# A change to a kernel

A Trainium2 kernel in raw Bass. Each change is traced through the code before it is run; then its result is given, and at the end why.

## The inputs

From the reference program:

~~~python
D_MODEL = 1024
BATCH = 1
SEQ = 256
DEPTH = 2
HEAD_DIM = 64
NA_HEADS = 8
DIFF_HEADS = 4
GQA_Q_HEADS = 8
GQA_KV_HEADS = 2
BRANCH_WIDTH = 512
N_BRANCHES = 3
D_FF = 2816
GRID_W = 64
NA_WIN_ROWS = 8
NA_WIN_COLS = 16
WINDOW = 128
BLOCK = 128
T5_BUCKETS = 32
T5_MAX_DIST = 128
T5_HEADS = DIFF_HEADS + GQA_Q_HEADS
NEG_INF = -1e30
EPS = 1e-6
PROJ_SPLITS = (
    NA_HEADS * HEAD_DIM, NA_HEADS * HEAD_DIM, NA_HEADS * HEAD_DIM,
    DIFF_HEADS * 2 * HEAD_DIM, DIFF_HEADS * 2 * HEAD_DIM, DIFF_HEADS * 2 * HEAD_DIM,
    GQA_Q_HEADS * HEAD_DIM, GQA_KV_HEADS * HEAD_DIM, GQA_KV_HEADS * HEAD_DIM,
)
W_IN_COLS = sum(PROJ_SPLITS)
PROJ_OFFSETS = tuple(sum(PROJ_SPLITS[:i + 1]) for i in range(len(PROJ_SPLITS) - 1))
DEPTH_2 = 1
CTX_LEN = 256
ATTN_HEADS = 8
ATTN_KV_HEADS = 2
GQA_GROUP = ATTN_HEADS // ATTN_KV_HEADS
RET_HEADS = 4
RET_QK_DIM = 64
RET_V_DIM = 128
ATTN_WIDTH = ATTN_HEADS * HEAD_DIM
RET_WIDTH = RET_HEADS * RET_V_DIM
PROJ_DIM = sum(PROJ_SIZES)
def setup_inputs(seed=0):
    out = dict(first_inputs(seed))
    for name, value in second_inputs(seed + 1).items():
        if name != "x":
            out[name + "_2"] = value
    return out
def setup_inputs(seed=0):
    import zlib
    import numpy as np
    out = dict(_drawn_inputs(seed))
    spreads = {}
    factors = {'b_gate': 8.0,
     'na_rpb': 3.671,
     'diff_subln_g': 3.543,
     'gqa_sink': 8.0,
     'b_ada_2': 5.007,
     'norm1_g_2': 3.627,
     'attn_q_norm_2': 8.0,
     'attn_k_norm_2': 8.0,
     'ret_gn_g_2': 5.542,
     'ret_gn_b_2': 8.0,
     'norm2_g_2': 3.077,
     'moe_b_grp_2': 8.0,
     'moe_b_exp_2': 7.673}
    for name, (base, spread) in spreads.items():
        noise = np.random.default_rng([zlib.crc32(name.encode()), seed]).standard_normal(out[name].shape)
        drawn = base * np.exp(spread * noise) if base else spread * noise
        out[name] = jnp.asarray(drawn.astype(out[name].dtype))
    for name, factor in factors.items():
        out[name] = (out[name] * factor).astype(out[name].dtype)
    return out
~~~

## The kernel

This version passes the check below. Parts that the changes do not touch are left out, as marked.

~~~python
import math
from contextlib import ExitStack
import numpy as np
import concourse.bass as bass
from concourse import mybir
ALU = mybir.AluOpType
ACT = mybir.ActivationFunctionType
F32 = mybir.dt.float32
FR = mybir.dt.float32r
U32 = mybir.dt.uint32
I32 = mybir.dt.int32
AX = mybir.AxisListType
P = 128
T = 256
TT = T // P
D = 1024
KD = D // P
DEPTH = 2
FF_BLOCKS = 2816 // 256
BR = 3
HD = 64
NA_H, DIFF_H, GQA_H = 8, 4, 8
NEG = -1e30
EPS = 1e-6
NA_ROWS = 7
NA_RUN = 5 * P + 64
# ... lines 27 to 29 left out
SLOTS = 64
QUAD = 4
BLOCKS = -(-((T * TOP_K + EXPERTS * (SLOTS - 1)) // SLOTS) // QUAD) * QUAD
COMMON = EXPERTS
# ... lines 34 to 38 left out
PIECE = 1024
WORK = 4
CONST = {}
# ... lines 42 to 50 left out
VEC = {}
# ... lines 52 to 60 left out
        at, n = CONST[name]
# ... lines 62 to 70 left out
    row, col = (t // 64).astype(np.float32), (t % 64).astype(np.float32)
# ... lines 72 to 91 left out
    first = np.array([8, 12, 16, 23, 32, 46, 64, 91])
# ... lines 93 to 101 left out
ADA_UNITS = 24
# ... lines 103 to 108 stand in the diff
        plan.extend([(kind, key, c, 0), (kind, key, c, 1)])
    def ffn(key):
        for b in range(FF_BLOCKS + 1):
            if b < FF_BLOCKS:
                add("ffn_gate", key, b)
                add("ffn_up", key, b)
            if b:
                add("ffn_down", key, b - 1)
# ... lines 117 to 133 left out
        for kind in ("moe_gate", "moe_up", "moe_down"):
# ... lines 135 to 137 left out
class Due:
    def __init__(self):
        self.seen = {}
    def __call__(self, sem, n=1):
        self.seen[id(sem)] = self.seen.get(id(sem), 0) + n
        return self.seen[id(sem)]
# ... lines 144 to 148 left out
    def step(self, k=1):
        self.n += k
        return self.n - 1
def build(nc, I, out):
    ctx = ExitStack()
    with ctx:
        def sb(name, shape, dt=F32):
            return ctx.enter_context(nc.sbuf_tensor(name, shape, dt))
        def ev(name):
            return ctx.enter_context(nc.semaphore(name))
        ps = ctx.enter_context(nc.psum_tensor("ps", [P, 8, 512], F32))
# ... lines 160 to 164 left out
        xT = sb("xT", [P, KD, T])
# ... lines 166 to 171 stand in the diff
        eps = sb("eps", [P, 1])
# ... lines 173 to 181 left out
        bgh = sb("bgh", [P, 48])
# ... lines 183 to 204 left out
        hl = sb("hl", [P, KD, T], FR)
        def zone(*wanted):
            with ExitStack() as place_of:
                return [place_of.enter_context(nc.sbuf_tensor(*w)) for w in wanted]
        V, QK, yT, gT, Z, T5, S, PT, hh = zone(
            ("V", [P, TT, 1152], F32), ("QK", [P, 22, T], F32), ("yT", [P, 12, T], F32), ("gT", [P, 16, T], F32),
# ... lines 211 to 217 stand in the diff
        h2h, h2l, XT, Sel, Sel_a, SelW, SelW_a, SelT, sgE, hidE, hidT, yS, \
            place, slot, blocks, scan, first, ring_zone = zone(
# ... lines 220 to 225 left out
            ("ring_zone", [P, RING - RING_OVER, PIECE], F32))
# ... lines 227 to 233 stand in the diff
        padt = PT[:, 0, 256:384]
        lamrow = S[:, 0, :]
        lamprod = S[:, 1, 0:256]
        t5row = S[0:12, 2, :]
        bucket = S[0:32, 3, :]
        ada_row = PT[:, 1, :].rearrange("p (a n) -> p a n", a=2)
        cT, hcT = gT[:, 0:8, :], gT[:, 8:16, :]
        Dm = gT[:, :, :].rearrange("p (h k) t -> p h k t", h=4)
# ... lines 242 to 249 left out
        def const(name, rows=P):
            at, n = CONST[name]
            return C[0:rows, at:at + n]
        def col(name, k=0):
            return vec[:, VEC[name][0] + k:VEC[name][0] + k + 1]
# ... lines 255 to 257 left out
        ident, anti = const("ident"), const("anti")
        na_scr = nc.dram_tensor("na_scr", (DEPTH * NA_H * NA_ROWS, P), F32, kind="Internal").ap()
        t5_scr = nc.dram_tensor("t5_scr", (12, 512), F32, kind="Internal").ap()
# ... lines 261 to 265 left out
        high_ready = ev("high_ready")
# ... lines 267 to 275 stand in the diff
        x_tiles = ev("x_tiles")
        sq_ready = ev("squares_ready")
        rms = ev("rms_ready")
        h_ready = ev("normed_ready")
        sg_ready = ev("silu_ready")
# ... lines 281 to 283 left out
        gate_ready = ev("tanh_ready")
# ... lines 285 to 292 left out
        pad_load = ev("pad_load")
        scr = ev("scratch_written")
        r_load = ev("shifted_load")
        t5r = ev("t5_rows_ready")
# ... lines 297 to 307 left out
        last_ready = ev("last_results_ready")
# ... lines 309 to 315 stand in the diff
        split_no = {i: n for n, i in enumerate(split_at)}
# ... lines 317 to 325 left out
        def may_split(n, used, free=0):
# ... lines 327 to 351 left out
        def _(sp):
# ... lines 353 to 383 left out
            spread(rb[:, 4:36], I["moe_b_exp_2"], 32)
# ... lines 385 to 398 stand in the diff
                    kind, key, c, half = plan[i]
                    if kind == "ffn_gate" and half == 0 and ada_unit(*key, c) is not None:
                        load_ada(ada_unit(*key, c))
                    if i == moe_at:
                        sp.wait_ge(pair_used, len(split_at))
# ... lines 404 to 414 left out
                    sp.dma_start(tile.rearrange("p (k n) -> p k n", k=src.shape[1]), src).then_inc(loaded, 16)
                    if plan[i] == ("w_in2", 0, 0, 0):
                        sp.dma_start(moe_const[:, :], I["consts"][:, CONST_MOE:]).then_inc(moe_load, 16)
                    if plan[i] == ("ffn_gate", (1, 1), 3, 0):
                        sp.dma_start(ctok, I["ctx_2"][0].rearrange("(a p) n -> p a n", p=P)).then_inc(cload, 16)
            stream(0, RAW)
            sp.wait_ge(pad_ready, due(pad_ready))
            for l in range(DEPTH):
                for h in range(NA_H):
                    at = (l * NA_H + h) * NA_ROWS
                    sp.dma_start(padt[at:at + NA_ROWS, 48:79], I["na_rpb"][l, h, 4:11, :]).then_inc(pad_load, 16)
            stream(RAW, moe_at)
            sp.wait_ge(table_ready, 1)
            stream(moe_at, rest_at)
            with sp.If(sp.value_load(expert_of[0:1, 63:64], min_val=0, max_val=BLOCKS) > COMMON):
                stream(rest_at, len(plan))
            for j in range(4):
                sp.wait_ge(otile, due(otile))
# ... lines 433 to 437 left out
        def _(pe):
# ... lines 439 to 441 left out
            def mm(o, lhsT, rhs, start, stop, then=None, **kw):
                ins = nc.tensor.matmul(o, lhsT, rhs, start=start, stop=stop, skip_group_check=True, **kw)
                if then is not None:
                    ins.then_inc(then, 1)
                elif st["pairs"]:
                    ins.then_inc(pair_used, st["pairs"])
                    st["pairs"] = 0
                elif st["ada"]:
                    ins.then_inc(ada_used, st["ada"])
                    st["ada"] = 0
                elif st["plain"]:
                    ins.then_inc(plain_used, st["plain"])
                    st["plain"] = 0
                return ins
# ... lines 456 to 459 left out
            def begin():
                if turns.n >= WORK:
                    pe.wait_ge(work_free, turns.n - WORK + 1)
                return ps[:, turns.bank(), :]
            def dve_did(n):
                pe.wait_ge(work_free, n + 1)
            def take(kind):
                i = st["taken"]
                assert plan[i][0] == kind, (plan[i], kind)
                st["taken"] += 1
                if i in split_no:
                    n = split_no[i]
                    pe.wait_ge(low_ready, n + 1)
                    return split_place(n)[0:2]
                tile, loaded, count = piece_place(i)
                pe.wait_ge(loaded, count)
                return tile
# ... lines 477 to 482 left out
            def h_at(k, a=0, n=T):
                return hh[:, k, a:a + n], hl[:, k, a:a + n]
# ... lines 485 to 495 stand in the diff
            def ada_columns(u):
                dve_did(ada_turn[u])
                bank = begin()
                for f in range(2):
# ... lines 500 to 505 stand in the diff
                    if k % 2 == 0:
                        pe.wait_ge(sq_ready, due(sq_ready))
                    mm(bank[:, 0:T], ones[:, :], mT[:, k, :], k == 0, k == KD - 1,
                       then=work_ready if k == KD - 1 else None)
                turns.step()
            def two_tiles(kind, bank, h_wait=False, then=None):
# ... lines 512 to 521 left out
            def ffn(l, i):
                for b in range(FF_BLOCKS + 1):
# ... lines 524 to 535 stand in the diff
                        for f in range(2):
                            w = take("ffn_down")
                            hid = at((hid_h[:, c % 2, :], hid_l[:, c % 2, :]), f * T, T)
                            for n in range(KD):
# ... lines 540 to 546 stand in the diff
            bank = begin()
            nc.tensor.transpose(bank[:, 0:VEC_A], vrow[0:VEC_A, 0, :], ident[0:VEC_A, 0:VEC_A])
            nc.tensor.transpose(bank[:, 128:128 + VEC_B], vrow[0:VEC_B, 1, :],
                                               ident[0:VEC_B, 0:VEC_B]).then_inc(work_ready, 1)
            turns.step()
            pe.wait_ge(xload, due(xload, 16))
            for b in range(4):
# ... lines 554 to 559 left out
                ins.then_inc(work_ready, 1)
                turns.step()
            bank = begin()
            mm(bank[0:12, 0:512], table[:, :], bucket, True, True, then=work_ready)
# ... lines 564 to 586 stand in the diff
                    if c not in (4, 5, 10, 11, 14):
                        two_tiles("w_in", bank, h_wait=c == 0, then=work_ready)
                    else:
                        for half in range(2):
                            w = take("w_in")
                            for j in range(4):
# ... lines 593 to 597 left out
                                for tt in range(TT):
                                    mm3(bank[:, v0 + tt * n:v0 + (tt + 1) * n], h_at(k, tt * P, P),
                                        at(w, j * 256 + 256 - n, n), k == 0 and tt == 0 and c != 14, end,
# ... lines 601 to 606 stand in the diff
                    if s < 24:
                        branch, i = s // 8, s % 8
# ... lines 609 to 618 left out
                        for q in range(TT):
                            mm(bank[:, q * T:(q + 1) * T], QK[base:base + 64, qt_, q * P:(q + 1) * P],
                               QK[base:base + 64, kt_, :], True, True, then=work_ready if q else None)
# ... lines 622 to 628 stand in the diff
                                last = i % 2 == 1 and j == 3
# ... lines 630 to 684 left out
                for c in range(4):
                    for half in range(2):
                        w = take("w_o")
                        for f in range(2):
                            for j in range(4):
                                k = 4 * half + j
                                if c == 0 and f == 0:
# ... lines 692 to 700 stand in the diff
            for b in range(4):
# ... lines 702 to 947 left out
        def _(act):
# ... lines 949 to 951 left out
            def look():
                act.wait_ge(work_ready, turns.n + 1)
                return ps[:, turns.bank(), :]
            def halves(free=0):
                while may_split(st["split"], st["used"], free):
                    n = st["split"]
                    i = split_at[n]
                    act.wait_ge(raw_loaded[i % RAW], 16 * (i // RAW + 1))
                    high, _, before = split_place(n)
                    if before >= 0:
                        act.wait_ge(pair_used, before + 1)
                    nc.scalar.activation(high, W[:, i % RAW, :], ACT.Copy).then_inc(high_ready, 1)
                    st["split"] += 1
# ... lines 965 to 976 stand in the diff
                else:
                    bank = look()
                if rs_free:
# ... lines 980 to 998 stand in the diff
                used(2)
            def load_na_bias(l):
                for half in range(2):
# ... lines 1002 to 1016 stand in the diff
            act.wait_ge(act_setup, due(act_setup))
            nc.scalar.activation(lf[:, :], dect[:, :], ACT.Ln, bias=1.0).then_inc(act_setup, 1)
            turns.step()
            act.wait_ge(work_free, 1)
            nc.scalar.activation(sc_[:, :, 0], cols("c"), ACT.Silu)
            nc.scalar.activation(sc_[:, :, 1], cols("c_ctx"), ACT.Silu).then_inc(act_setup, 1)
# ... lines 1023 to 1042 stand in the diff
                        b = s % 4
                        used(1)
                        act.wait_ge(smax, due(smax))
                        if s >= 16:
                            h = s - 16
                            for q in range(TT):
                                nc.scalar.activation(es[:, b, q:q + 1], sink[:, l * 8 + h:l * 8 + h + 1], ACT.Exp,
                                                     bias=nm[:, b, q:q + 1])
                        for q in range(TT):
                            ins = nc.scalar.activation(S[:, b, q * T:(q + 1) * T], S[:, b, q * T:(q + 1) * T], ACT.Exp,
# ... lines 1053 to 1064 stand in the diff
                    u = s - 1
# ... lines 1066 to 1070 left out
                    if s == 18:
                        act.wait_ge(work_free, turns.n)
                        nc.scalar.activation(QK[:, 0:4, :], yT[:, 4:8, :], ACT.Square).then_inc(sq_ready, 1)
                        for j in range(2):
                            bank = look()
# ... lines 1076 to 1086 stand in the diff
            norm(cT, rs_free=turns.n)
            def evac_wait(n):
                act.wait_ge(work_free, n + 1)
# ... lines 1090 to 1177 left out
        def _(dve):
# ... lines 1179 to 1182 left out
            def take():
                dve.wait_ge(work_ready, turns.n + 1)
                return ps[:, turns.bank(), :]
            def give(ins):
                ins.then_inc(work_free, 1)
                return turns.step()
            def given():
                dve.wait_ge(work_free, turns.n)
            def link(ins):
                ins.then_inc(order, 1)
                dve.wait_ge(order, due(order))
            def rests(free=0):
                while may_split(st["split"], st["used"], free):
                    n = st["split"]
                    i = split_at[n]
                    dve.wait_ge(high_ready, n + 1)
                    high, low, _ = split_place(n)
                    v.tensor_tensor(low, W[:, i % RAW, :], high.bitcast(F32), ALU.subtract).then_inc(low_ready, 1)
                    st["split"] += 1
# ... lines 1202 to 1221 stand in the diff
                    v.reciprocal(rstd[:, :], rs[:, :]).then_inc(last_norm, 1)
                    dve.wait_ge(last_norm, 1)
                else:
                    take()
                    dve.wait_ge(rms, due(rms))
# ... lines 1227 to 1240 left out
            def residual(scale, waited=False):
                if not waited:
                    dve.wait_ge(acc_ready, due(acc_ready))
                for b in range(4):
                    x2 = flat(xT[:, 2 * b:2 * b + 2, :])
                    if scale is None or isinstance(scale, float):
                        v.scalar_tensor_tensor(out=x2, in0=ps[:, b, :], scalar=scale, in1=x2,
                                                           op0=ALU.mult, op1=ALU.add).then_inc(x_tiles, 1)
                    else:
                        for f in range(2):
                            k = 2 * b + f
                            ins = v.scalar_tensor_tensor(out=xT[:, k, :], in0=ps[:, b, f * T:(f + 1) * T],
                                                         scalar=scale(k), in1=xT[:, k, :],
                                                         op0=ALU.mult, op1=ALU.add)
                        ins.then_inc(x_tiles, 1)
# ... lines 1256 to 1258 left out
            def ada_columns(u):
                bank = take()
# ... lines 1261 to 1283 stand in the diff
                used(2)
            v.memset(sc_[:, :, :], 0.0)
            link(v.memset(padt, 0.0))
            v.memset(eps[:, :], EPS).then_inc(pad_ready, 1)
# ... lines 1288 to 1308 left out
            for b in range(4):
# ... lines 1310 to 1312 left out
                v.tensor_copy(rt[:, 0, b:b + 1], eps[:, :]).then_inc(x_tiles, 1)
            bank = take()
# ... lines 1315 to 1320 stand in the diff
            v.tensor_scalar(dect[:, :], lf[:, :], -1.0, None, ALU.mult)
            for l in range(DEPTH):
                link(v.tensor_tensor(neglam[:, l:l + 1], lamt[:, 4 + 2 * l + 1:4 + 2 * l + 2],
                                     lamt[:, 4 + 2 * l:4 + 2 * l + 1], ALU.subtract))
# ... lines 1325 to 1365 stand in the diff
                            v.tensor_scalar(nm[:, b, :], mx[:, b, :], sink[:, l * 8 + i:l * 8 + i + 1], -1.0,
# ... lines 1367 to 1399 left out
                    if s == 18:
                        for j in range(2):
# ... lines 1402 to 1406 left out
                            for h in (2 * j, 2 * j + 1):
                                v.scalar_tensor_tensor(
                                    out=yT[:, 4 + h, :], in0=yT[:, 4 + h, :], scalar=subg[:, l:l + 1],
# ... lines 1410 to 1415 stand in the diff
                        link(v.reciprocal(rc[:, b, :], sm[:, b, :]))
# ... lines 1417 to 1429 left out
                        if s % 2 == 1:
# ... lines 1431 to 1440 stand in the diff
                give(v.reciprocal(rstd[:, :], rs[:, :]))
# ... lines 1442 to 1721 left out
            residual(lambda k: MOD[:, 40 + k, 0:1], waited=True)
            norm(xT, hT, lambda k: col("final2", k), last=True)
            for j in range(4):
                tt, q = j // 2, j % 2
                dve.wait_ge(last_ready, j + 2)
# ... lines 1727 to 1733 stand in the diff
          "ret_decay_fwd_2", "ret_decay_bwd_2", "ret_gn_g_2", "ret_gn_b_2", "w_out_2", "norm2_g_2", "moe_w_grp_2",
# ... lines 1735 to 1750 left out
~~~

## The check

Each version is built for the chip and then run in the instruction-level simulator with its race detector on. The run must end, and the outputs must be finite and agree with the reference within bounds. A version can fail by a data race, a semaphore race, a deadlock, NaN or inf, wrong values, a read of memory that it has not written, or a refusal by the build. The simulator fills memory that was never written with NaN and refuses most reads of bytes that still belong to an earlier tile.

## Change 1, to the kernel above

~~~diff
--- before.py
+++ after.py
@@ -103,6 +103,12 @@
 ADA_PER_FFN = 6
 def ada_unit(l, i, b):
     return (2 * l + i) * ADA_PER_FFN + b // 2 if b % 2 == 0 else None
+def bias_tables(l, i, b):
+    if i or not 1 <= b < FF_BLOCKS:
+        return []
+    tables = [("t5", h) for h in range(12)] + [("na", h) for h in range(NA_H)]
+    at = 2 * (b - 1)
+    return [t for t in tables[at:at + 2] if l == 0 or t[0] == "na"]
 def stream_plan():
     plan = []
     def add(kind, key, c):
@@ -166,6 +172,7 @@
         mT = sb("mT", [P, KD, T])
         rs = sb("rs", [P, T])
         rstd = sb("rstd", [P, T])
+        rstd_of = sb("rstd_of", [P, TT])
         C = sb("C", [P, CONST_KEPT])
         ones = sb("ones", [P, P])
         vec = sb("vec", [P, 256])
@@ -211,7 +218,7 @@
             ("Z", [P, NA_H, 6 * 64], F32), ("T5", [P, 12, 3 * P], F32), ("S", [P, 4, 2 * T], F32),
             ("PT", [P, 2, 2 * T], F32), ("hh", [P, KD, T], FR))
         _, R5, ada_w = zone(("V_and_QK", [P, TT * 1152 + 22 * T], F32), ("R5", [P, 12, 3 * P], F32),
-                            ("ada_w", [P, 4, PIECE], F32))
+                            ("ada_w", [P, 2, PIECE], F32))
         R5 = R5[:, :, :]
         hid_h, hid_l = zone(("hid_h", [P, 2, 2 * T], FR), ("hid_l", [P, 2, 2 * T], FR))
         hT = zone(("gap", [P, ZONE // 4], F32), ("hT", [P, KD, T], F32))[1]
@@ -227,7 +234,7 @@
         flat = lambda a: a.rearrange("p a b -> p (a b)")
         sg, hid_f = S[:, 0:2, :], S[:, 2:4, :]
         R = flat(QK[:, :, :]).rearrange("p (h n) -> p h n", h=NA_H)
-        xtok = flat(hT[:, :, :]).rearrange("p (a n) -> p a n", a=TT)
+        xtok = flat(mT[:, :, :]).rearrange("p (a n) -> p a n", a=TT)
         ctok = flat(yT[:, 0:8, :]).rearrange("p (a n) -> p a n", a=TT)
         otok = flat(mT[:, :, :]).rearrange("p (a n) -> p a n", a=TT)
         vrow = PT[:, 0, 0:256].rearrange("p (a n) -> p a n", a=2)
@@ -267,9 +274,13 @@
         low_ready = ev("low_ready")
         pair_used = ev("pair_used")
         plain_used = ev("plain_used")
-        norm_f = ev("norm_ready")
         norm_h = ev("norm_high_ready")
         gate_done = ev("gate_done")
+        gate_scaled = ev("gate_scaled")
+        sum_ready = ev("sum_of_squares_ready")
+        part_ready = ev("partial_sums_ready")
+        rstd_ready = ev("norm_factor_ready")
+        turned_ready = ev("norm_factor_turned")
         work_ready = ev("work_ready")
         work_free = ev("work_free")
         acc_ready = ev("acc_ready")
@@ -309,7 +320,7 @@
         last_norm = ev("last_norm_factor_ready")
         otile = ev("out_tile_ready")
         stored = ev("out_stored")
-        ada_loaded = [ev(f"ada_loaded{i}") for i in range(2)]
+        ada_loaded = ev("ada_loaded")
         ada_used = ev("ada_used")
         plan = stream_plan()
         split_at = [i for i, piece in enumerate(plan) if piece[0] in SPLIT]
@@ -385,14 +396,14 @@
             sp.dma_start(WR[:, :, 0:4], I["moe_w_grp_2"][0].rearrange("(k p) n -> p k n", p=P)).then_inc(loads, 16)
             sp.dma_start(WR[:, :, 4:36], I["moe_w_exp_2"][0].rearrange("(k p) n -> p k n", p=P)).then_inc(loads, 16)
             def load_ada(u):
-                if u >= 2:
-                    sp.wait_ge(ada_used, u - 1)
+                if u >= 1:
+                    sp.wait_ge(ada_used, u)
                 if u in (ADA_PER_FFN, 3 * ADA_PER_FFN):
                     sp.wait_ge(m_ready, KD * (u // (2 * ADA_PER_FFN) + 1))
                 w = I["w_ada_2"][0].rearrange("(k p) n -> p k n", p=P)
                 for half in range(2):
-                    sp.dma_start(ada_w[:, u % 2 * 2 + half, :].rearrange("p (k n) -> p k n", k=4),
-                                 w[:, 4 * half:4 * half + 4, u * 256:(u + 1) * 256]).then_inc(ada_loaded[u % 2], 16)
+                    sp.dma_start(ada_w[:, half, :].rearrange("p (k n) -> p k n", k=4),
+                                 w[:, 4 * half:4 * half + 4, u * 256:(u + 1) * 256]).then_inc(ada_loaded, 16)
             def stream(first, last):
                 expert = {}
                 for i in range(first, last):
@@ -485,11 +496,11 @@
             ada_turn = {}
             def ada_rows(u):
                 bank = begin()
-                pe.wait_ge(ada_loaded[u % 2], 32 * (u // 2 + 1))
+                pe.wait_ge(ada_loaded, 32 * (u + 1))
                 for half in range(2):
                     for j in range(4):
                         mm(bank[32 * j:32 * j + 32, 0:256], sc_[:, 4 * half + j, :],
-                           ada_w[:, u % 2 * 2 + half, j * 256:(j + 1) * 256], half == 0, half == 1,
+                           ada_w[:, half, j * 256:(j + 1) * 256], half == 0, half == 1,
                            then=work_ready if half and j == 3 else None)
                 st["ada"] += 1
                 ada_turn[u] = turns.step()
@@ -500,6 +511,33 @@
                     mm(bank[:, 2 * f:2 * f + 2], ada_row[:, u % 2, f * P:(f + 1) * P], const("ada_sum"),
                        f == 0, f == 1, then=work_ready if f else None)
                 turns.step()
+            def squares_by_strip():
+                for k in range(KD):
+                    if k % 2 == 0:
+                        pe.wait_ge(sq_ready, due(sq_ready))
+                    at = k % 4 * 32
+                    mm(ps[at:at + 32, 0, 0:T], ones[:, 0:32], mT[:, k, :], k < 4, k >= 4,
+                       then=sum_ready if k == KD - 1 else None)
+            def squares_of_strips():
+                pe.wait_ge(part_ready, due(part_ready))
+                mm(ps[:, 1, 0:T], ones[:, :], rs[:, :], True, True, then=sum_ready)
+            def turn_factor():
+                pe.wait_ge(rstd_ready, due(rstd_ready))
+                for tt in range(TT):
+                    mm(ps[:, 0, tt:tt + 1], rstd[0:1, tt * P:(tt + 1) * P], ones[0:1, 0:1], tt == 0, tt == 1,
+                       then=turned_ready if tt else None)
+            def bias(l, i, b):
+                for kind, h in bias_tables(l, i, b):
+                    if h == 0 and (l, kind) != (0, "na"):
+                        pe.wait_ge(r_load, due(r_load, 32 if l else 48))
+                    bank = begin()
+                    if kind == "t5":
+                        mm(bank[:, 0:384], anti, R5[:, h, :], True, True, then=work_ready)
+                    else:
+                        src = R[:, h, 0:640].rearrange("p (a n) -> p a n", n=P)[:, :, 0:64]
+                        mm(bank[:, 0:320], anti, src, True, True)
+                        mm(bank[:, 320:384], anti, R[:, h, 640:704], True, True, then=work_ready)
+                    turns.step()
             def norm():
                 bank = begin()
                 for k in range(KD):
@@ -524,12 +562,17 @@
                     if b < FF_BLOCKS:
                         two_tiles("ffn_gate", begin(), h_wait=b == 0, then=work_ready)
                         turns.step()
+                        if b == 0:
+                            squares_by_strip()
                         two_tiles("ffn_up", begin(), then=work_ready)
                         turns.step()
+                        if b == 0:
+                            squares_of_strips()
                     if b % 2 == 0:
                         ada_rows(ada_unit(l, i, b))
                     else:
                         ada_columns(ada_unit(l, i, b - 1))
+                    bias(l, i, b)
                     if b:
                         c = b - 1
                         pe.wait_ge(hid_ready, due(hid_ready))
@@ -540,7 +583,7 @@
                                 end = c == FF_BLOCKS - 1 and f == 1
                                 mm3(ps[:, n // 2, (n % 2) * T:(n % 2 + 1) * T], at(w, n * P), hid,
                                     c == 0 and f == 0 and n % 2 == 0, end,
-                                    then=acc_ready if end and n == KD - 1 else None)
+                                    then=acc_ready if end and n % 2 == 1 else None)
                             done_pair()
             pe.wait_ge(loads, LOADED)
             pe.wait_ge(setup, due(setup))
@@ -564,23 +607,7 @@
             turns.step()
             pe.wait_ge(act_setup, due(act_setup, 3))
             for l in range(DEPTH):
-                norm()
                 ffn(l, 0)
-                norm()
-                if l == 0:
-                    pe.wait_ge(r_load, due(r_load, 16 + 32))
-                    for h in range(12):
-                        bank = begin()
-                        mm(bank[:, 0:384], anti, R5[:, h, :], True, True, then=work_ready)
-                        turns.step()
-                else:
-                    pe.wait_ge(r_load, due(r_load, 32))
-                for h in range(NA_H):
-                    bank = begin()
-                    src = R[:, h, 0:640].rearrange("p (a n) -> p a n", n=P)[:, :, 0:64]
-                    mm(bank[:, 0:320], anti, src, True, True)
-                    mm(bank[:, 320:384], anti, R[:, h, 640:704], True, True, then=work_ready)
-                    turns.step()
                 proj = {}
                 for c in range(15):
                     bank = begin()
@@ -601,6 +628,12 @@
                                         then=work_ready if end and tt else None)
                             done_pair()
                     proj[c] = turns.step()
+                    if c == 0:
+                        squares_by_strip()
+                    if c == 1:
+                        squares_of_strips()
+                    if c == 2:
+                        turn_factor()
                 t_idx, pv_idx = {}, {}
                 chunk = {}
                 for s in range(36):
@@ -622,7 +655,7 @@
                         turns.step()
                         m = l * 12 + s // 2
                         if i % 2 == 0 and s >= 4:
-                            pe.wait_ge(gate_ready, m - 1)
+                            pe.wait_ge(gate_scaled, m - 1)
                         w = take("w_gate")
                         for f in range(2):
                             for j in range(4):
@@ -692,9 +725,8 @@
                                     pe.wait_ge(m_ready, due(m_ready))
                                 mm(ps[:, c, f * T:(f + 1) * T], w[:, j * 256 + f * P:j * 256 + (f + 1) * P],
                                    mT[:, k, :], half + f + j == 0, k == KD - 1,
-                                   then=acc_ready if c == 3 and f and k == KD - 1 else None)
+                                   then=acc_ready if f and k == KD - 1 else None)
                         done_plain()
-                norm()
                 ffn(l, 1)
             norm()
             pe.wait_ge(cload, due(cload, 16))
@@ -965,12 +997,27 @@
             def used(n):
                 st["used"] += n
                 halves()
-            def norm(src, split=False, last=False, rs_free=0):
+            def round_and_square(gain, early=False):
+                for b in range(4):
+                    act.wait_ge(x_tiles, due(x_tiles))
+                    for k in (2 * b, 2 * b + 1):
+                        nc.scalar.activation(hh[:, k, :], xT[:, k, :], ACT.Copy, scale=gain(k)).then_inc(norm_h, 1)
+                if early:
+                    halves(free=2)
+                for b in range(4):
+                    nc.scalar.activation(mT[:, 2 * b:2 * b + 2, :], xT[:, 2 * b:2 * b + 2, :], ACT.Square)\
+                        .then_inc(sq_ready, 1)
+            def strips_out():
+                act.wait_ge(sum_ready, due(sum_ready))
+                nc.scalar.activation(rs[:, :], ps[:, 0, 0:T], ACT.Copy).then_inc(part_ready, 1)
+            def root():
+                act.wait_ge(sum_ready, due(sum_ready))
+                nc.scalar.activation(rs[:, :], ps[:, 1, 0:T], ACT.Sqrt, bias=eps[:, :], scale=1.0 / (32 * D))\
+                    .then_inc(rms, 1)
+            def norm(src, last=False, rs_free=0):
                 for b in range(4):
                     act.wait_ge(x_tiles, due(x_tiles))
                     nc.scalar.activation(mT[:, 2 * b:2 * b + 2, :], src[:, 2 * b:2 * b + 2, :], ACT.Square).then_inc(sq_ready, 1)
-                if split:
-                    halves(free=2)
                 if last:
                     act.wait_ge(last_ready, 1)
                     bank = ps[:, WORK, :]
@@ -980,19 +1027,19 @@
                     act.wait_ge(work_free, rs_free)
                 nc.scalar.activation(rs[:, :], bank[:, 0:T], ACT.Sqrt, bias=eps[:, :], scale=1.0 / D).then_inc(rms, 1)
                 turns.step()
-            def round_norm():
-                for k in range(KD):
-                    act.wait_ge(norm_f, due(norm_f))
-                    nc.scalar.activation(hh[:, k, :], mT[:, k, :], ACT.Copy).then_inc(norm_h, 1)
-            def ffn():
+            def ffn(l, i):
                 for b in range(FF_BLOCKS):
                     used(2)
-                    bank = look()
-                    nc.scalar.activation(sg[:, b % 2, :], bank, ACT.Silu).then_inc(sg_ready, 1)
+                    if b == 0:
+                        used(2)
+                        strips_out()
+                        root()
+                    act.wait_ge(work_free, turns.n + 1)
+                    nc.scalar.activation(sg[:, b % 2, :], sg[:, b % 2, :], ACT.Silu).then_inc(sg_ready, 1)
                     turns.step()
-                    used(2)
-                    turns.step()
-                    turns.step()
+                    if b:
+                        used(2)
+                    turns.step(2 + len(bias_tables(l, i, b)))
                     if b:
                         used(2)
                 turns.step()
@@ -1002,15 +1049,6 @@
                     first = (l * NA_H * NA_ROWS + half) * P
                     src = bass.AP(tensor=na_scr.tensor, offset=first, ap=[[1, 64], [NA_ROWS * P, NA_H], [1, NA_RUN]])
                     act.dma_start(R[half * 64:half * 64 + 64, :, :], src).then_inc(r_load, 16)
-            def store_bias_rows():
-                act.wait_ge(pad_load, due(pad_load, 16 * DEPTH * NA_H))
-                act.dma_start(na_scr, padt[0:DEPTH * NA_H * NA_ROWS, :]).then_inc(scr, 16)
-                act.wait_ge(t5r, due(t5r))
-                act.dma_start(t5_scr, t5row).then_inc(scr, 16)
-                act.wait_ge(scr, due(scr, 32))
-                src = bass.AP(tensor=t5_scr.tensor, offset=0, ap=[[1, P], [512, 12], [1, 3 * P]])
-                act.dma_start(R5, src).then_inc(r_load, 16)
-                load_na_bias(0)
             act.wait_ge(setup, due(setup, 2))
             nc.scalar.activation(lamt[:, 4:8], lamt[:, 0:4], ACT.Exp)
             nc.scalar.activation(dect[:, :], dect[:, :], ACT.Exp).then_inc(act_setup, 1)
@@ -1023,20 +1061,17 @@
             turns.step(4)
             turns.step()
             for l in range(DEPTH):
-                norm(xT, split=True)
-                round_norm()
-                if l == 0:
-                    store_bias_rows()
-                ffn()
-                norm(xT, split=True)
-                round_norm()
-                if l == 0:
-                    turns.step(12)
-                turns.step(NA_H)
+                round_and_square(lambda k: col("norm_g", l * 24 + k), early=l == 0)
+                ffn(l, 0)
+                round_and_square(lambda k: col("norm_g", l * 24 + 8 + k))
                 for c in range(15):
                     used(2)
                     act.wait_ge(work_ready, turns.n + 1)
                     turns.step()
+                    if c == 0:
+                        strips_out()
+                    if c == 1:
+                        root()
                 for s in range(36):
                     if s < 24:
                         turns.step()
@@ -1053,12 +1088,12 @@
                                                        bias=nm[:, b, q:q + 1], accum_out=sm[:, b, q:q + 1])
                         ins.then_inc(exps, 1)
                         if s % 2 == 1:
-                            act.wait_ge(gate_done, due(gate_done))
+                            act.wait_ge(gate_scaled, due(gate_scaled))
                             for f in range(2):
                                 t = s - 1 + f
-                                ins = nc.scalar.activation(
-                                    gT[:, (t // 8 % 2) * 8 + t % 8, :], ps[:, (l * 12 + s // 2) % 2, f * T:(f + 1) * T],
-                                    ACT.Tanh, bias=bgh[:, l * 24 + t:l * 24 + t + 1], scale=0.5)
+                                g = gT[:, (t // 8 % 2) * 8 + t % 8, :]
+                                ins = nc.scalar.activation(g, g, ACT.Tanh, bias=bgh[:, l * 24 + t:l * 24 + t + 1],
+                                                           scale=0.5)
                             ins.then_inc(gate_ready, 1)
                     if 0 <= s - 12 < 24:
                         turns.step()
@@ -1076,11 +1111,10 @@
                             nc.scalar.activation(QK[:, 4 + 2 * j:6 + 2 * j, :], bank[:, 0:512], ACT.Sqrt,
                                                          bias=eps[:, :], scale=1.0 / P).then_inc(rms, 1)
                             turns.step()
-                norm(xT, split=True)
+                round_and_square(lambda k: col("norm_g", l * 24 + 16 + k))
                 if l + 1 < DEPTH:
                     load_na_bias(l + 1)
-                round_norm()
-                ffn()
+                ffn(l, 1)
             norm(xT)
             turns.step(4)
             norm(xT)
@@ -1202,20 +1236,34 @@
             def used(n):
                 st["used"] += n
                 rests()
-            def split_norm(gain):
-                rests(free=2)
-                take()
+            def low(k, gain):
+                dve.wait_ge(norm_h, due(norm_h))
+                v.scalar_tensor_tensor(out=hl[:, k, :], in0=xT[:, k, :], scalar=gain(k), in1=hh[:, k, :].bitcast(F32),
+                                       op0=ALU.mult, op1=ALU.subtract).then_inc(h_ready, 1)
+            def update(b, scale):
+                dve.wait_ge(acc_ready, due(acc_ready))
+                x2 = flat(xT[:, 2 * b:2 * b + 2, :])
+                v.scalar_tensor_tensor(out=x2, in0=ps[:, b, :], scalar=scale, in1=x2,
+                                       op0=ALU.mult, op1=ALU.add).then_inc(x_tiles, 1)
+            def update_and_split(scale, gain):
+                update(0, scale)
+                update(1, scale)
+                low(0, gain)
+                low(1, gain)
+                update(2, scale)
+                low(2, gain)
+                low(3, gain)
+                update(3, scale)
+                for k in range(4, KD):
+                    low(k, gain)
+            def norm_factor():
                 dve.wait_ge(rms, due(rms))
-                give(v.reciprocal(rstd[:, :], rs[:, :]))
-                given()
-                for k in range(KD + 1):
-                    if k < KD:
-                        v.scalar_tensor_tensor(out=mT[:, k, :], in0=xT[:, k, :], scalar=gain(k), in1=rstd[:, :],
-                                               op0=ALU.mult, op1=ALU.mult).then_inc(norm_f, 1)
-                    if k:
-                        dve.wait_ge(norm_h, due(norm_h))
-                        v.tensor_tensor(hl[:, k - 1, :], mT[:, k - 1, :], hh[:, k - 1, :].bitcast(F32),
-                                        ALU.subtract).then_inc(h_ready, 1)
+                v.reciprocal(rstd[:, :], rs[:, :]).then_inc(rstd_ready, 1)
+                dve.wait_ge(rstd_ready, due(rstd_ready))
+            def by_two(a):
+                return a.rearrange("p (a t) -> p a t", a=2)
+            def factor_by_two():
+                return rstd[:, :].rearrange("p (a t) -> p a t", a=1).to_broadcast([P, 2, T])
             def norm(src, dst, gain, shift=None, pairs=False, last=False):
                 if last:
                     dve.wait_ge(rms, due(rms))
@@ -1261,23 +1309,38 @@
                 bias = cols("b_ada")[:, 2 * u:2 * u + 2].rearrange("p (a n) -> p a n", n=1).to_broadcast([P, 2, 2])
                 give(v.tensor_tensor(MOD[:, 2 * u:2 * u + 2, :], bank[:, 0:4].rearrange("p (a n) -> p a n", n=2),
                                      bias, ALU.add))
+            def bias(l, i, b):
+                for kind, h in bias_tables(l, i, b):
+                    bank = take()
+                    if kind == "t5":
+                        give(v.tensor_copy(T5[:, h, :], bank[:, 0:384]))
+                    else:
+                        mask = const("na_mask").rearrange("p (a n) -> p a n", a=1).to_broadcast([P, 6, 64])
+                        give(v.tensor_tensor(Z[:, h, :].rearrange("p (a n) -> p a n", a=6),
+                                             bank[:, 0:384].rearrange("p (a n) -> p a n", a=6), mask, ALU.add))
             def ffn(l, i):
                 for b in range(FF_BLOCKS):
                     used(2)
-                    take()
+                    if b == 0:
+                        used(2)
+                        norm_factor()
+                    bank = take()
+                    give(v.tensor_tensor(by_two(sg[:, b % 2, :]), by_two(bank), factor_by_two(), ALU.mult))
+                    if b:
+                        used(2)
+                    bank = take()
+                    give(v.tensor_tensor(by_two(hid_f[:, b % 2, :]), by_two(bank), factor_by_two(), ALU.mult))
+                    given()
                     dve.wait_ge(sg_ready, due(sg_ready))
-                    turns.step()
-                    used(2)
-                    up = take()
-                    v.tensor_tensor(hid_f[:, b % 2, :], sg[:, b % 2, :], up, ALU.mult).then_inc(work_free, 1)
-                    give(v.tensor_tensor(hid_h[:, b % 2, :], sg[:, b % 2, :], up, ALU.mult))
-                    given()
+                    link(v.tensor_tensor(hid_f[:, b % 2, :], sg[:, b % 2, :], hid_f[:, b % 2, :], ALU.mult))
+                    link(v.tensor_copy(hid_h[:, b % 2, :], hid_f[:, b % 2, :]))
                     v.tensor_tensor(hid_l[:, b % 2, :], hid_f[:, b % 2, :], hid_h[:, b % 2, :].bitcast(F32),
                                     ALU.subtract).then_inc(hid_ready, 1)
                     if b % 2 == 0:
                         ada_rows(ada_unit(l, i, b))
                     else:
                         ada_columns(ada_unit(l, i, b - 1))
+                    bias(l, i, b)
                     if b:
                         used(2)
                 ada_columns(ada_unit(l, i, FF_BLOCKS - 1))
@@ -1315,6 +1378,9 @@
             give(v.tensor_tensor(t5row, bank[0:12, :], PT[0:12, 1, :], ALU.add))
             given()
             v.tensor_copy(rt[:, 1, 0:1], eps[:, :]).then_inc(t5r, 1)
+            for k in range(KD):
+                low(k, lambda k: col("norm_g", k))
+            rests(free=2)
             dve.wait_ge(act_setup, due(act_setup, 2))
             link(v.tensor_tensor(lf[:, :], dec[:, :], lf[:, :], ALU.subtract))
             v.tensor_scalar(lf256[:, :], lf[:, :], 256.0, None, ALU.mult)
@@ -1325,41 +1391,44 @@
                 link(v.tensor_tensor(neglam[:, l:l + 1], neglam[:, l:l + 1], const("lam_init")[:, l:l + 1],
                                      ALU.subtract))
             for l in range(DEPTH):
-                split_norm(lambda k: col("norm_g", l * 24 + k))
                 ffn(l, 0)
-                residual(0.5)
-                split_norm(lambda k: col("norm_g", l * 24 + 8 + k))
-                if l == 0:
-                    for h in range(12):
-                        bank = take()
-                        give(v.tensor_copy(T5[:, h, :], bank[:, 0:384]))
-                for h in range(NA_H):
+                update_and_split(0.5, lambda k: col("norm_g", l * 24 + 8 + k))
+                for c in range(15):
+                    if c != 1:
+                        used(2)
+                    if c == 0:
+                        used(2)
+                        norm_factor()
                     bank = take()
-                    mask = const("na_mask").rearrange("p (a n) -> p a n", a=1).to_broadcast([P, 6, 64])
-                    give(v.tensor_tensor(Z[:, h, :].rearrange("p (a n) -> p a n", a=6),
-                                         bank[:, 0:384].rearrange("p (a n) -> p a n", a=6), mask, ALU.add))
-                for c in range(15):
-                    used(2)
-                    bank = take()
+                    if c == 4:
+                        dve.wait_ge(turned_ready, due(turned_ready))
+                        link(v.tensor_copy(rstd_of[:, :], ps[:, 0, 0:TT]))
                     if c in (4, 5, 10, 11):
                         at = (c - 4) * 256 if c < 6 else 512 + (c - 10) * 256
-                        give(v.tensor_copy(V[:, :, at:at + 256], bank.rearrange("p (a n) -> p a n", a=2)))
+                        for tt in range(TT):
+                            ins = v.tensor_scalar(V[:, tt, at:at + 256], bank[:, tt * 256:(tt + 1) * 256],
+                                                  rstd_of[:, tt:tt + 1], None, ALU.mult)
+                        give(ins)
                     elif c == 14:
-                        v.tensor_copy(QK[:, 20, :], bank[:, 0:T])
-                        v.tensor_copy(QK[0:64, 21, :], bank[64:128, 0:T])
-                        v.tensor_copy(QK[64:128, 21, :], bank[0:64, 0:T])
-                        give(v.tensor_copy(V[:, :, 1024:1152], bank[:, T:2 * T].rearrange("p (a n) -> p a n", a=2)))
+                        v.tensor_tensor(QK[:, 20, :], bank[:, 0:T], rstd[:, :], ALU.mult)
+                        v.tensor_tensor(QK[0:64, 21, :], bank[64:128, 0:T], rstd[0:64, :], ALU.mult)
+                        v.tensor_tensor(QK[64:128, 21, :], bank[0:64, 0:T], rstd[64:128, :], ALU.mult)
+                        for tt in range(TT):
+                            ins = v.tensor_scalar(V[:, tt, 1024:1152], bank[:, T + tt * P:T + (tt + 1) * P],
+                                                  rstd_of[:, tt:tt + 1], None, ALU.mult)
+                        give(ins)
                     else:
                         tile = {0: 0, 1: 2, 2: 4, 3: 6, 6: 8, 7: 10, 8: 12, 9: 14, 12: 16, 13: 18}[c]
                         scale = HD ** -0.5 if c in (0, 1, 6, 7, 12, 13) else 1.0
-                        give(v.tensor_scalar(flat(QK[:, tile:tile + 2, :]), bank, scale, None, ALU.mult))
+                        give(v.scalar_tensor_tensor(out=QK[:, tile:tile + 2, :], in0=by_two(bank), scalar=scale,
+                                                    in1=factor_by_two(), op0=ALU.mult, op1=ALU.mult))
                 for s in range(36):
                     if s < 24:
                         branch, i, b = s // 8, s % 8, s % 4
                         bank = take()
-                        bias = Z[:, i, :] if branch == 0 else T5[:, i // 2 if branch == 1 else 4 + i, :]
-                        v.tensor_tensor(S[:, b, 0:T], bank[:, 0:T], bias[:, P:3 * P], ALU.add)
-                        give(v.tensor_tensor(S[:, b, T:2 * T], bank[:, T:2 * T], bias[:, 0:2 * P], ALU.add))
+                        table_b = Z[:, i, :] if branch == 0 else T5[:, i // 2 if branch == 1 else 4 + i, :]
+                        v.tensor_tensor(S[:, b, 0:T], bank[:, 0:T], table_b[:, P:3 * P], ALU.add)
+                        give(v.tensor_tensor(S[:, b, T:2 * T], bank[:, T:2 * T], table_b[:, 0:2 * P], ALU.add))
                         given()
                         link(v.tensor_reduce(mx[:, b, :], S[:, b, :].rearrange("p (a n) -> p a n", a=2), AX.X, ALU.max))
                         if branch == 2:
@@ -1410,6 +1479,11 @@
                                     in1=QK[:, 4 + h, :], op0=ALU.mult, op1=ALU.mult).then_inc(yn_ready, 1)
                     if s < 24:
                         branch, i, b = s // 8, s % 8, s % 4
+                        if s % 2 == 1:
+                            dve.wait_ge(gate_done, due(gate_done))
+                            v.tensor_tensor(gT[:, (branch % 2) * 8 + i - 1:(branch % 2) * 8 + i + 1, :],
+                                            by_two(ps[:, (l * 12 + s // 2) % 2, :]), factor_by_two(), ALU.mult)\
+                                .then_inc(gate_scaled, 1)
                         dve.wait_ge(exps, due(exps))
                         if branch == 2:
                             link(v.tensor_tensor(sm[:, b, :], sm[:, b, :], es[:, b, :], ALU.add))
@@ -1431,10 +1505,13 @@
                             dve.wait_ge(gate_ready, due(gate_ready))
                             g = flat(gT[:, (branch % 2) * 8 + i - 1:(branch % 2) * 8 + i + 1, :])
                             link(v.tensor_scalar(g, g, 0.5, 0.5, ALU.mult, ALU.add))
-                residual(1.0)
-                split_norm(lambda k: col("norm_g", l * 24 + 16 + k))
+                update_and_split(1.0, lambda k: col("norm_g", l * 24 + 16 + k))
                 ffn(l, 1)
-                residual(0.5)
+                if l + 1 < DEPTH:
+                    update_and_split(0.5, lambda k: col("norm_g", (l + 1) * 24 + k))
+                else:
+                    for b in range(4):
+                        update(b, 0.5)
             def scaled(src, dst):
                 take()
                 dve.wait_ge(rms, due(rms))
@@ -1727,7 +1804,20 @@
                 v.tensor_copy(otok[:, tt, q * 512:(q + 1) * 512], ps[:, WORK + (j + 1) % WORK, :]).then_inc(otile, 1)
         @block.gpsimd
         def _(pool):
-            pass
+            due = Due()
+            def store_bias_rows():
+                pool.wait_ge(pad_load, due(pad_load, 16 * DEPTH * NA_H))
+                pool.dma_start(na_scr, padt[0:DEPTH * NA_H * NA_ROWS, :]).then_inc(scr, 16)
+                pool.wait_ge(t5r, due(t5r))
+                pool.dma_start(t5_scr, t5row).then_inc(scr, 16)
+                pool.wait_ge(scr, due(scr, 32))
+                src = bass.AP(tensor=t5_scr.tensor, offset=0, ap=[[1, P], [512, 12], [1, 3 * P]])
+                pool.dma_start(R5, src).then_inc(r_load, 16)
+                for half in range(2):
+                    first = half * P
+                    src = bass.AP(tensor=na_scr.tensor, offset=first, ap=[[1, 64], [NA_ROWS * P, NA_H], [1, NA_RUN]])
+                    pool.dma_start(R[half * 64:half * 64 + 64, :, :], src).then_inc(r_load, 16)
+            store_bias_rows()
 _NAMES = ["x", "w_in", "w_branch", "w_gate", "b_gate", "w_o", "norm_g", "final_g", "ffn_w_gate", "ffn_w_up",
           "ffn_w_down", "na_rpb", "diff_lambda", "diff_subln_g", "gqa_sink", "rel_bias_table", "c_2", "ctx_2",
           "c_ctx_2", "w_ada_2", "b_ada_2", "norm1_g_2", "w_in_2", "attn_q_norm_2", "attn_k_norm_2",
~~~

### Trace

1. The hunks in order.
 - `bias_tables`: two tables per ffn block b=1..10 of ffn(l,0).
 - `rstd_of` [P,2] is new; `ada_w` shrinks from 4 to 2 pieces.
 - `xtok` moves from hT to mT.
 - Semaphores: `norm_f` goes; `gate_scaled`, `sum_ready`, `part_ready`, `rstd_ready`, `turned_ready` arrive; `ada_loaded` becomes one.
 - PE: strip sums into ps bank 0, total into bank 1, `turn_factor`, `bias`; acc_ready per bank.
 - ACT: `round_and_square`, `strips_out`, `root`, in-place Silu and Tanh.
 - DVE: `low`, `update_and_split`, `norm_factor`; scaling moves to the evacuations.
 - Pool: `store_bias_rows`.

2. Table count. b=1..10 gives `at` 0..18, so 20 entries: b=1..6 the 12 t5, b=7..10 the 8 na. For l=1 only na, b=7..10. PE, ACT and DVE use one function: `turns.step(2 + len(...))` on ACT covers up, ada and tables. Per block PE takes gate, up, ada, tables. The final `ada_columns` is ACT's trailing `turns.step()`. The counts agree.

3. Bias waits. In l=0, PE waits at ("t5",0) for 48 and skips na; Pool raises 16+32=48. In l=1, 32 more gives 80, from `load_na_bias(1)`. R5 overlays the V and QK zone together with R and `ada_w`. V is TT*1152 = 2304 floats and QK 5632, so R5 starts at 7936 floats, beyond QK. `ada_w` follows it. R in QK is read until b=10, and QK is written after ffn(l,0), in PE-work order. That closes.

4. Does `ada_w` with one slot deadlock? `load_ada(u)` waits for `ada_used >= u`. It is issued when ffn_gate piece c, half 0, streams, ahead of the PE. `ada_used` for u-1 is raised by a later mm after `ada_rows(u-1)`, at block b=c-2. Before PE needs the gate of block c, it passes ada_rows at c-2 and many matmuls, the first free one after it carrying `st["ada"]` unless `pairs` goes first. No wait there depends on the blocked stream except pieces up to c-1, all issued earlier. At u=6 the previous unit is block 10 of ffn(0,0), whose following mms include ffn_down for c=9. The semaphore value is cumulative: 32*(u+1) with all loads serialized, so 32 per unit cannot be met by a later unit. It closes.

5. Who orders `ada_w` against what lies in its bytes? The zone shrinks, and `m_ready` waits stay at u=6 and 18. The left-out zones decide other overlays; nothing printed conflicts.

6. `xtok` in mT. The load goes to mT, PE transposes it, then ACT's first Square writes mT in `round_and_square`. ACT waits four `x_tiles`, each after the DVE copy of transposed banks, and each follows PE's reads. All four are waited before the first Square. Closed.

7. First norm. ACT Copy into hh waits x_tiles; the gain is `col("norm_g")`, in vec, which DVE copied from the bank. Its copy precedes or follows x_tiles in left-out lines 1288-1308. The transpose of vrow takes turn 0, and `act.wait_ge(work_free, 1)` covers it. The x `turns.step` accounting is unchanged.

8. Does hh share zone bytes with anything in setup? V..hh are distinct in one zone call. `hT` is at gap ZONE//4, where xtok used to lie, with hh possibly under it: hence the move. hl is separate. Closed.

9. DVE `low` in setup: eight `norm_h` waits after `t5r`. ACT `round_and_square(early)` waits x_tiles, which is raised before. DVE afterwards does `act_setup` work; ACT's `act.wait_ge(act_setup, due(act_setup))` with Ln comes before round_and_square. In order, ACT does Exp (act_setup 1), then waits `due(act_setup)`, meets it alone, does Ln (2), then Silu (3). DVE waits 2 after `low`. ACT does not wait on DVE's post-low work. `halves(free=2)` in ACT waits pair_used only with before>=0, and raw_loaded from SP. SP stream(0,RAW) comes before pad_ready. Closed.

10. PE first ffn: `pe.wait_ge(act_setup, due(act_setup, 3))`, then h_wait for h_ready. ACT squares are raised as four sq_ready. PE's `squares_by_strip` waits four times.

11. Strip matmuls: `at = k%4*32`, outputs ps[at:at+32, 0, 0:256], lhsT ones[:,0:32], K=128. Start on k<4, each in its own quadrant; the zero region is bank × quadrant, so each clears only its own. Sum: strip j holds k=j and k=j+4, replicated on 32 rows. Then ones^T·rs sums 128 rows = 32 × total, and scale 1/(32·D) undoes it. Right. Column tiles of one bank in different quadrants are allowed.

12. Which previous reader held bank 0? At ffn(l,0), l=0: are banks 0-3 the accumulators? begin() uses turns.bank(), presumably WORK+..., as `ps[:, WORK + ...]` shows. In ffn, banks 0..3 were last read by `update` before x_tiles → squares → sq_ready, so the strip write follows. In l=0, the x transposes went to left-out banks; x_tiles covers them. ACT reads bank 0 in `strips_out`, PE writes bank 1 after part_ready, ACT reads bank 1. Then ffn_down at b=1 starts bank 0 with `start`; hid_ready for block 0 follows rms and rstd. Ordered.

13. Does `sum_ready` carry two meanings? PE raises 1 on the strips, then waits part_ready, raises 2. ACT waits 1, 2. One-at-a-time, ordered. `rs` is written by ACT (strips), read by PE, rewritten by ACT after sum_ready 2, which the matmul's completion raises. But the earlier DVE reciprocal read of rs must precede the next strips write: DVE's norm_factor precedes its evacuations of many turns, which ACT waits for. In the first norm rs is fresh.

14. mT reuse. Square writes mT while PE may still read it: at the end of attention, w_o reads mT; acc_ready per bank c is raised at k=7 of each c, and x_tiles 4 needs bank 3's acc. All four x_tiles precede the squares. For c=0..3 loops, order holds. In ffn, mT is read by strips only, long before. DVE m writes of mT come later than the squares' PE reads via rstd. `f` loop of w_o: `f and k == KD-1` once per c: four increments. For ffn_down: `end and n % 2 == 1`, f==1 of the last block: n=1,3,5,7, four. Columns n and n-1 of the bank are then complete, in PE order.

15. DVE update of bank 0 while PE writes banks 1-3 is bank-disjoint. `update` alters xT, then `low` reads xT at k: same-engine read-after-write. `low(0)` waits norm_h from ACT, which waited x_tiles from update(0): transitively complete. `low(2)` after update(2): norm_h count 3 needs x_tiles 2, raised by update(1), covering k=2,3. low(4) needs x_tiles 3. Good.

16. hh/hl overwritten while PE reads? After ffn(l,0), hh is rewritten from the gate-up matmuls of block 10, finished before acc_ready. After attention, w_gate matmuls read hh and finished before. For ffn start the same. Closed.

17. ffn evacuation. The gate turn: DVE writes sg scaled and gives; ACT waits `work_free, turns.n+1` and runs Silu in place. DVE writes hid_f, `given()` waits both, then sg_ready, the product and copy linked, and the low part, which raises hid_ready. sg[b%2] overwrite two blocks later is on DVE after its link. hid_h/hid_l overwritten at b+2 need PE's ffn_down of b: PE's hid_ready wait b+2's gate turn comes after ffn_down b (issued in iteration b+1). For b+2, PE order puts gate b+2 after it. Closed. S rows sg/hid_f overlay `lamrow`, `t5row`, `bucket`: sg = S[:,0:2], hid_f = S[:,2:4]. t5row = S[0:12,2,:] is now read by the Pool DMA to t5_scr.

18. Who orders DVE's hid_f write (S[:,2,:], b=0) after that DMA read? Formerly ACT issued the store and waited `scr` 32 before `ffn()`, so Silu and sg_ready held DVE back. Now Pool alone waits scr; the DVE chain to hid_f waits rms and work_ready. PE's first wait on r_load is in `bias(0,0,1)`, after block 0. DVE's block 0 hid_f write at up turn comes from PE's `two_tiles("ffn_up")`, with no wait on scr or r_load. ACT's `root` waits only sum_ready. SP has no scr wait in the printed lines.

19. Could a left-out line order it? DVE lines 1315-1320, which stand in the diff, hold the t5r raise and no wait on scr. `rests`, `used`, `take` wait high_ready and work_ready. `high_ready` comes from raw_loaded, from SP. SP waits only pad_ready before its na_rpb loads, then streams. No path from scr to hid_f at b=0 is printed.

20. The same for padt = PT[:,0,256:384] and ada_row = PT[:,1,:]: ada rows write row 1 only, so padt is untouched until attention. R5 and QK destinations are ordered by r_load. Destination QK/R bytes in setup are otherwise unused. The sole exposed buffer is t5row, partitions 0..11 of S slot 2.

21. Remaining places. In attention, `turn_factor` writes ps bank 0 after rstd_ready; the first reader was ACT, ordered via sum_ready. DVE reads bank 0 at c=4 before the gate matmul start at s=0, whose S evacuations follow. `rstd_ready` counts: norm_factor eleven-fold counters on DVE increment every norm; PE's `due(rstd_ready)` counts only turn_factor calls, so in l=0 it asks 1 although ffn already raised 1. Thus the wait passes before the attention reciprocal writes rstd.

22. Step 21 tested: `due` is PE's; ffn's PE code never calls `due(rstd_ready)`. At l=0 turn_factor (after c=2), the wait is for 1, met since ffn(0,0). DVE writes the new rstd in c=0 after root, which ACT does after c=1's matmuls. Work banks are four, so c=2 needs no wait on DVE's c=0. PE can therefore read rstd[0:1] before or during the reciprocal: an unordered read, and stale values scaling V. On PE, squares_of_strips waits part_ready only, and c=2 matmuls follow; w pieces wait low_ready, which DVE raises through `used(2)` run before norm_factor, and perhaps later ones too. DVE `c != 1` puts c=1's pieces in c=0, before norm_factor; c=2's `used(2)` comes after norm_factor. Pieces may be split ahead by `may_split`, whose depth is left out, so order by low_ready is not certain. The wait names a value met by another increment.

23. Forecast. The step 18 race is met first: DVE's block 0 hid_f write against Pool's DMA read of t5row, with nothing printed between them. Step 22 is a second unordered or mis-met wait, reached later. Both are races over memory, so a data race is expected; real timing would likely leave values right in the first.

Verdict before the run: it fails with a data race (chance of passing: 14 in 100).

### Result

The version failed with a data race.

~~~text
RaceCondition: Single-core race (core 0)
WRITE(S) without proper synchronization with prior op READ(S) that updates scratch_written to 32, but this WRITE only waited on scratch_written >= 0. The prior op is SDMA packets on SWDGE queue 0 (qPoolDynamic) engines 0,1,2,3,4,5,6,7,8,9,10,11 (#1 on engine 0).
Prior Instruction I-23616 :  PL DMACopy wait:S[t5_rows_ready]>=1 out=[dt.float32@t5_scr_set:[[512, 12], [1, 512]]] in=[dt.float32@S_set+1024:[[2048, 12], [1, 512]]] queue=qPoolDynamic mode=Copy oob_is_err=True cce_op=AluOpType.bypass single_packet=False ant_dge_precooked=False  update:S[scratch_written]+=16
Current Instruction I-19651 : DVE TensorTensor wait:S[work_ready]>=8 out=[dt.float32@S_set+1024:[[2048, 128], [1, 512]]] in=[dt.float32@ps_set+3584:[[4096, 128], [1, 512]], dt.float32@rstd_set:[[256, 128], [0, 2], [1, 256]]] op=AluOpType.mult  update:S[work_free]++1
~~~

## Trying a fix

Step 18 found this: I-23616 is Pool's store of t5row, I-19651 the first hid_f write on DVE; scratch_written 32 is never waited for there. Step 22's rstd_ready slip is mended too: of six raises, turn_factor needs counts 2 and 5, not 1 and 2.

~~~diff
--- before.py
+++ after.py
@@ -522,6 +522,6 @@
                 pe.wait_ge(part_ready, due(part_ready))
                 mm(ps[:, 1, 0:T], ones[:, :], rs[:, :], True, True, then=sum_ready)
-            def turn_factor():
-                pe.wait_ge(rstd_ready, due(rstd_ready))
+            def turn_factor(l):
+                pe.wait_ge(rstd_ready, 3 * l + 2)
                 for tt in range(TT):
                     mm(ps[:, 0, tt:tt + 1], rstd[0:1, tt * P:(tt + 1) * P], ones[0:1, 0:1], tt == 0, tt == 1,
@@ -634,5 +634,5 @@
                         squares_of_strips()
                     if c == 2:
-                        turn_factor()
+                        turn_factor(l)
                 t_idx, pv_idx = {}, {}
                 chunk = {}
@@ -1391,4 +1391,5 @@
                 link(v.tensor_tensor(neglam[:, l:l + 1], neglam[:, l:l + 1], const("lam_init")[:, l:l + 1],
                                      ALU.subtract))
+            dve.wait_ge(scr, 32)
             for l in range(DEPTH):
                 ffn(l, 0)
~~~

The two stores raise scr to exactly 32, and Pool needs only pad_load and t5r, both due before the new DVE wait, so it cannot deadlock. PE waits after c=2 for a factor that depends on PE only through c=1, so that also closes. The main risk is another hidden fault in the large change, in an overlay or a count resting on left-out lines. Chance of passing: 77 in 100.

The patched version stopped with an error in the simulator.

~~~text
RuntimeError: Attempt to update semaphore #142 shifted_load but it's being used by a software dma
~~~

### A second try, on top of the first

The t5row race no longer shows; the run went on to a second fault of the change that it had hidden. The message says that semaphore 142, shifted_load, is held by a software DMA when something else updates it. That semaphore is r_load. Change 1 moved the three first loads to Pool, whose DMAs are software generated and raise it by 16 each, 48 in all. The two loads of load_na_bias(1) stayed on act.dma_start, a hardware queue, and raise the same r_load by 32. Those are its only printed raises. A repair must keep the two kinds of DMA on separate semaphores, so the ACT loads get their own and PE waits on it for 32 when l is 1. The scr semaphore has only Pool DMAs.

~~~diff
--- before.py
+++ after.py
@@ -305,4 +305,5 @@
         scr = ev("scratch_written")
         r_load = ev("shifted_load")
+        r_load_next = ev("shifted_load_next")
         t5r = ev("t5_rows_ready")
         dpart = ev("decay_arg_ready")
@@ -530,5 +531,6 @@
                 for kind, h in bias_tables(l, i, b):
                     if h == 0 and (l, kind) != (0, "na"):
-                        pe.wait_ge(r_load, due(r_load, 32 if l else 48))
+                        shifted = r_load_next if l else r_load
+                        pe.wait_ge(shifted, due(shifted, 32 if l else 48))
                     bank = begin()
                     if kind == "t5":
@@ -1049,5 +1051,5 @@
                     first = (l * NA_H * NA_ROWS + half) * P
                     src = bass.AP(tensor=na_scr.tensor, offset=first, ap=[[1, 64], [NA_ROWS * P, NA_H], [1, NA_RUN]])
-                    act.dma_start(R[half * 64:half * 64 + 64, :, :], src).then_inc(r_load, 16)
+                    act.dma_start(R[half * 64:half * 64 + 64, :, :], src).then_inc(r_load_next, 16)
             act.wait_ge(setup, due(setup, 2))
             nc.scalar.activation(lamt[:, 4:8], lamt[:, 0:4], ACT.Exp)
~~~

Pool alone now raises r_load, to 48, and ACT alone raises the new semaphore, to 32, which PE meets once at the first na table of l=1. The ACT loads still follow the Pool stores through PE's wait for 48. One more semaphore should fit. The run may now reach a race or wrong value later in the second layer that neither message could show, perhaps in left-out lines. Chance of passing: 82 in 100.

The patched version passed the check.

The run confirms that the kernel passes with `scr`, `rstd_ready` and the split load semaphores mended; the patched version was not run on a chip. The patch cures the race. `dve.wait_ge(scr, 32)` stands before the whole layer loop, so the factor and the gate turn also wait; just before the first up evacuation would do. "A repair must keep" is too strong: one kind of issuer for all five loads also serves. No run tested the `rstd_ready` hunk alone.

## Why change 1 failed

The deciding rule is the Trainium skill's DMA page: of the values of a DMA's semaphore, only its full completion count shows it finished. Before the change, ACT's own wait on `scr` ahead of `ffn()` supplied that count, and `sg_ready` passed the order on to DVE. A chip can be harmed too, since nothing makes DVE wait and `t5_scr` could receive FFN values. How often is not run.

The second fault has its rule in the simulator's refusal: a semaphore in use by a software DMA may not be updated by another kind of issuer. Before the change every printed raise of `r_load` came from ACT, so the two kinds never met on it.

The trace in hindsight. The forecast of the trace was right, by the real cause: steps 17 to 19 decided it.

Step 21 is false in "eleven-fold counters": `norm_factor` runs three times per layer, six in all. Its conclusion holds for l=0, where PE asks for 1 though 2 is needed. l=1 asks for 2 where 5 is needed. Step 21 also names the wrong semaphore for ACT's read of bank 0: `part_ready`, which PE waits for in `squares_of_strips`, puts that read before the write of `turn_factor`; `sum_ready` runs the other way, from PE to ACT.

Step 3 is false in "R5 overlays the V and QK zone": it starts at float 7936, after both, as the same step says. It adds Pool's 48 and ACT's 32 to 80 on one semaphore and closes there; the first try's run refused that mix, which no step looked for. Step 1 is too wide in "two tables per ffn block b=1..10 of ffn(l,0)": that holds for l=0 only, and step 2 gives l=1 correctly.

Steps 5, 7, 8 and 12 lean partly on left-out lines or guesses.

The result settles step 18. It does not settle step 22's fault: the patched version waits for `3 * l + 2`, giving 2 and 5, but no run had that wait as its one difference.

To carry over. When a DMA and its completion wait move to another engine, list every later write to the DMA's source bytes under all their names, and check that each is still ordered after the DMA's read, for example by a wait for the DMA's full completion count. List also every other raise of the moved DMAs' semaphores, and keep software and hardware DMAs off the same one. Where one semaphore is raised by several calls, count the raises before the wait against the value asked.
